# A change to a kernel

A Trainium2 kernel in raw Bass. Each change is traced through the code before it is run; then its result is given, and at the end why.

## The inputs

From the reference program:

~~~python
D_MODEL = 1024
BATCH = 1
SEQ = 512
DEPTH = 1
HEAD_DIM = 64
NA_HEADS = 8
NA_WIDTH = NA_HEADS * HEAD_DIM
NA_ROWS = 8
NA_COLS = 16
GRID_W = 64
DIL_PAIRS = ((128, 1), (512, 4), (2048, 16))
NB_GROUPS = len(DIL_PAIRS)
NB_HEADS_PER_GROUP = 4
NB_HEADS = NB_GROUPS * NB_HEADS_PER_GROUP
NB_WIDTH = NB_HEADS * HEAD_DIM
ALIBI_MAX_EXP = 8.0
LOCAL_QBLOCK = 64
D_FF = 2816
N_IN = 3 * NA_WIDTH + 3 * NB_WIDTH + 2 * D_MODEL
NORM_EPS = 1e-6
ATTN_SCALE = HEAD_DIM ** -0.5
DEPTH_2 = 2
PLE_DIM = 256
ROPE_THETA = 10000.0
EPS = 1e-6
NEG_INF = -1e30
A_HEADS = 8
A_KV_GROUPS = 2
A_CMP_LEN = 32
A_CMP_STRIDE = 16
A_CMP_HIDDEN = 256
A_SEL_LEN = 64
A_TOPK = 16
A_WINDOW = 512
A_Q_CHUNK = 128
A_FORCE_BONUS = 1e4
B_HEADS = 8
B_KV_HEADS = 2
B_WINDOW = 128
B_BLOCK = 128
C_HEADS = 8
C_Q_RANK = 256
C_KV_RANK = 256
C_NOPE = 64
C_ROPE = 32
C_V = 64
C_Q_BLOCK = 128
D_FF_2 = int(math.ceil(8 * D_MODEL / 3 / 256)) * 256
A_Q = A_HEADS * HEAD_DIM
A_KV = A_KV_GROUPS * HEAD_DIM
def setup_inputs(seed=0):
    out = dict(first_inputs(seed))
    for name, value in second_inputs(seed + 1).items():
        if name != "x":
            out[name + "_2"] = value
    return out
def setup_inputs(seed=0):
    import zlib
    import numpy as np
    out = dict(_drawn_inputs(seed))
    spreads = {}
    factors = {'ffn2_post_g': 3.46,
     'mix_norm_2': 4.234,
     'a_cmp_pos_k_2': 8.0,
     'b_sinks_2': 8.0,
     'c_q_norm_2': 8.0,
     'c_kv_norm_2': 8.0,
     'ple_norm_2': 7.033}
    for name, (base, spread) in spreads.items():
        noise = np.random.default_rng([zlib.crc32(name.encode()), seed]).standard_normal(out[name].shape)
        drawn = base * np.exp(spread * noise) if base else spread * noise
        out[name] = jnp.asarray(drawn.astype(out[name].dtype))
    for name, factor in factors.items():
        out[name] = (out[name] * factor).astype(out[name].dtype)
    return out
~~~

## The kernel

This version passes the check below. Parts that the changes do not touch are left out, as marked.

~~~python
from contextlib import ExitStack
import numpy as np
import concourse.bass as bass
from concourse import mybir
F32 = mybir.dt.float32
F32R = mybir.dt.float32r
I32 = mybir.dt.int32
ALU = mybir.AluOpType
ACT = mybir.ActivationFunctionType
AX = mybir.AxisListType.X
T = 512
DM = 1024
KC = 8
# ... lines 14 to 36 left out
LANDINGS = ([f"w{i}" for i in range(NRAW)] + [f"x{i}" for i in range(KC)] + ["g", "c"]
            + [f"m{i}" for i in range(NMISC)] + [f"h{i}" for i in range(NSWAP)] + [f"o{i}" for i in range(KC)])
# ... lines 39 to 69 left out
class Lane:
# ... lines 71 to 76 left out
    def wait_ge(self, *events):
        for ev in events:
            if ev is None or (self.dry and not isinstance(ev, list)):
                continue
            if isinstance(ev, list):
# ... lines 82 to 94 left out
class Ring:
# ... lines 96 to 108 left out
    def give(self, i, *events):
        self.free[i] = list(events)
        self.out.remove(i)
class Plan:
# ... lines 113 to 149 left out
        before = ("land", sem, self.landed[sem]) if sem in self.landed else None
# ... lines 151 to 159 left out
    def lay(self):
# ... lines 161 to 165 left out
        self.xT = t([128, KC, T], 0)
        self.hT = t([128, 2, KC, T], 16 * K, F32R)
        self.fT = t([128, KC, T], 16 * K)
# ... lines 169 to 172 left out
        self.gn = t([128, len(GAINS), KC], o)
        self.gcn = t([128, 8], o + 416)
        self.gh = t([128, 2, KC], o + 448)
# ... lines 176 to 190 left out
        self.acc_tok = None
# ... lines 192 to 201 left out
    def stream(self, ahead, on=("act", "dve")):
        u = len(self.units) - 1
        self.step("stream", load_to=u + ahead + 2, split_to=u + ahead, on=on)
# ... lines 205 to 213 left out
    def dense4(self, names, xs):
        got = [self.OB.take() for _ in names]
        us = [self.unit(name, m, 0, K, ahead=3 - k) for k, (name, m) in enumerate(names)]
        order = [(c, k) for c in range(KC - 2) for k in range(4)] + [(c, k) for k in range(4) for c in (KC - 2, KC - 1)]
        n = self.step("dense4", banks=[g[1] for g in got], bts=[g[2] for g in got], us=us, order=order,
                      xs=[xs(c) for c in range(KC)], load_to=us[3][0] + 4, split_to=us[3][0] + 2)
        self.stage()
        return [(g[0], g[1], (n, "pe", k)) for k, g in enumerate(got)]
    def turned(self):
        fs = list(self.turns)
        self.turns.clear()
        for fn in fs:
            fn()
    def stage(self):
        if self.queue:
            self.queue.pop(0)()
            if not self.factor_due:
                for fn in reversed(self.late):
                    fn()
                self.late.clear()
        self.turned()
    def split(self, hi, lo, src, *t):
        n = self.step("split", hi=hi, lo=lo, src=src, t=list(t))
        return [(n, "a"), (n, "d")]
    def square_in(self, src, first, *t, on="pool"):
        if first:
            n = self.step("square", src=src, q=None, f=self.acc_free, t=list(t))
            return (n, "a"), (n, "a")
        i, q, f = self.tmp.take()
        n = self.step("square", src=src, q=q, f=f, t=list(t), acc_t=self.acc_tok, on=on)
        self.tmp.give(i, (n, "p"))
        return (n, "p"), (n, "a")
    def rms(self, width, tok, dst, free, n=4, squares=(), summed=None):
        got, held = [], []
        summed = [] if summed is None else summed
        def first():
            b, bank, bt = self.PB.take()
            s = self.step("var", bank=bank, bt=bt, tok=tok, cols=n, width=width, v_free=self.v_free,
                          accs=squares or [[self.acc]])
            summed.append((s, "pe"))
            if not squares:
# ... lines 255 to 269 left out
    def gained(self, gi, c, *t):
        n = self.step("gain", gi=gi, c=c, t=list(t))
        return [(n, "a"), (n, "d")]
    def factor(self, n=4, behind=0):
        first, second, got = self.rms(DM, self.acc_tok, self.rstd[:], self.vec_now(), n=n)
# ... lines 275 to 284 left out
    def down(self, name, nk, xs, post, early=False, at=()):
        for m in range(KC):
# ... lines 287 to 289 left out
            parts = [(name, m, c0 * 128, list(range(c0, min(c0 + 8, nk)))) for c0 in range(0, nk, 8)]
            b, bank, tok = self.dense(parts, xs)
            if m == KC - 1 and early:
                self.stream(3)
            self.PB.give(b, *post(m, bank, tok))
    def add_post(self, free):
        ft = []
        def post(m, bank, tok):
            self.acc_tok, r = self.square_in(bank[:], m == 0, tok, on="dve" if m == KC - 1 else "pool")
# ... lines 299 to 340 left out
    def postnorm(self, gain, ft, xt, gi, product, store, n=4):
        first, second, got = self.rms(DM, self.acc_tok, self.rstd[:], self.vec_now())
        self.stream(4, on=("act",))
# ... lines 344 to 350 left out
        self.stream(4, on=("dve",))
        pt = product(3)
        store(3)
        new, ht = [], []
# ... lines 355 to 358 left out
        for c in range(KC):
            i, h, s = nxt
            b = (self.step("added", c=c, h=h, t=[(s, "h"), xt[c]]), "d")
            self.tmp.give(i, b)
            if c < KC - 1:
                nxt = normed(c + 1)
            ht.append(self.gained(gi, c, b, pt))
            new.append(b)
        for c in range(KC):
            self.acc_tok, r = self.square_in(self.xT[:, c, :], c == 0, new[c], on="dve")
            new[c] = [new[c], r]
        self.factor(n, behind=1)
        return new, ht
    def ffn(self, name, ht, hook=None, wide=False):
# ... lines 373 to 375 left out
        def gate_up(works, free):
            ws = []
            for j, ring, bg, g, tg, bu, u_, tu in works:
                i, s, f = self.tmp.take()
                ie, e1, fe = self.tmp.take()
                ws.append(dict(j=j, g=g, tg=tg, u=u_, tu=tu, s=s, f=f, e=e1, fe=fe, hi=hid[:, 0, j, :], lo=hid[:, 1, j, :],
                               slots=(i, ie)))
            n = self.step("swiglu", ws=ws, r=self.rf_tok, free=free)
            for W, (j, ring, bg, g, tg, bu, u_, tu) in zip(ws, works):
# ... lines 385 to 390 left out
        if wide:
            r = self.dense4([(name + "_g", 0), (name + "_u", 0), (name + "_g", 1), (name + "_u", 1)], self.hs(ht))
            j0 = 2
        for j in range(j0, FC):
            two = self.dense([(name + "_g", j, 0, list(range(8)))], self.hs(ht)) + self.dense(
                [(name + "_u", j, 0, list(range(8)))], self.hs(ht))
# ... lines 397 to 403 left out
    def attend(self, slots, fill=()):
# ... lines 405 to 408 left out
        for s in range(n + 2):
# ... lines 410 to 458 left out
            back, self.behind = self.behind, []
            for f in back:
# ... lines 461 to 483 left out
    def gates(self, name, ms, H):
        def one(m):
            ring = self.OB if self.inside and len(self.OB.out) + self.unopened < 3 else self.PB
            b, bank, tok = self.dense([(name, m, 0, list(range(8)))], H, ring=ring)
            def tangent():
                i, s, f = self.tmp.take()
                n = self.step("sigmoid", g=bank, tg=tok, s=s, f=f, r=self.rf_tok)
# ... lines 491 to 498 left out
    def batches(self, us):
# ... lines 500 to 511 left out
        return [list(two) for two in zip(*halves)]
# ... lines 513 to 522 left out
    def project(self, name, m, xs, dst, free, view=lambda a: a, M=128):
        return self.evacuate(self.PB, *self.dense([(name, m, 0, list(range(8)))], xs, M), dst, free, view=view, M=M)
# ... lines 525 to 535 left out
    def tokens_first(self, name, ncol, per, xs, dst, free, toks_of=None, nk=8, by=None):
# ... lines 537 to 539 left out
        for k0 in range(0, nk, per):
            u, wh, wl = self.unit(name, 0, k0 * ncol, per * ncol)
            ws = []
            for j in range(per):
                xh, xl, xt = xs(k0 + j)
                ws.append(dict(k=k0 + j, wh=wh[:, j * ncol:(j + 1) * ncol], wl=wl[:, j * ncol:(j + 1) * ncol], xt=xt,
# ... lines 546 to 553 left out
    def go(self):
# ... lines 555 to 560 left out
        xt = [self.landing(f"x{c}") for c in range(KC)]
# ... lines 562 to 565 left out
        ht = []
        for c in range(KC):
            ht.append(self.gained(0, c, xt[c]))
            if c == 0:
                self.step("stream", load_to=-1, split_to=0, on=("act", "dve"))
            self.acc_tok, r = self.square_in(self.xT[:, c, :], c == 0, xt[c])
        self.factor()
        xs = self.ffn("f1", ht, hook=self.rope_tables())
# ... lines 574 to 577 left out
        xt, ht = self.postnorm(lambda c: self.gh[:, 0, c:c + 1], ft, xt, 2, product, store)
        H = self.hs(ht)
# ... lines 580 to 726 left out
        mg = tile([128, 2, KC, T], RA + 40 * K, F32R)
        xs = self.merge(mg, fr, [
            ("ga", 0, [("bra", 0, list(range(4)))], lambda c: (oa[:, 0, c, :], oa[:, 1, c, :], oa_t)),
            ("gb", 0, [("brb", 0, list(range(6)))], lambda c: (ob[:, 0, c, :], ob[:, 1, c, :], ob_t[c]))], 4,
# ... lines 731 to 735 left out
        self.down("wo", KC, xs, post, early=True, at=((1, fetch), (4, halves)))
        xt, ht = self.postnorm(lambda c: self.gn[:, 3, c:c + 1], ft, xt, 4, product, store)
        xs = self.ffn("f2", ht, wide=True)
# ... lines 739 to 742 left out
        xt, ht = self.postnorm(lambda c: self.gh[:, 1, c:c + 1], ft, xt, 6, product, store)
        for L in range(2):
            xt, ht = self.layer(L, xt, ht)
        first, second, got = self.rms(DM, self.acc_tok, self.rstd[:], self.vec_now())
        first()
        second()
        for c in range(KC):
            i, h, f = tmp.take()
            n = self.step("final", c=c, h=h, f=f, r=got[0], t=xt[c])
# ... lines 752 to 788 left out
    def merge(self, mg, fr, branches, group, hooks=None, view=None):
        toks = [None] * KC
        back = Ring([self.tile([128, T], self.RA + (80 + 2 * i) * K) for i in range(4)])
        back.free = [[fr] for _ in range(4)]
        order = [(m0, n, m) for m0 in range(0, KC, group) for n in range(len(branches)) for m in range(m0, m0 + group)]
        got = []
        def fetch(j):
            if j < len(order):
                _, n, m = order[j]
                at, stored = self.gate_at[branches[n][0], branches[n][1] + m]
                i, g, f = back.take()
# ... lines 800 to 803 left out
        for j, (m0, n, m) in enumerate(order):
# ... lines 805 to 822 left out
            back.give(i, d)
# ... lines 824 to 839 left out
        before = ("land", sem, self.landed[sem]) if sem in self.landed else None
# ... lines 841 to 858 left out
    def layer(self, L, xt, ht):
# ... lines 860 to 862 left out
        H = self.hs(ht)
        fr = self.now()
        s_ = str(L)
# ... lines 866 to 882 left out
        def latents():
            summed = []
            low = tile([128, 4, T], RA + 24 * K)
            squares = [low[:, m, :] for m in range(4)]
            toks = [(self.step("copied", dst=squares[m], src=cf[:, m, :], t=[ct[m], fr], square=True), "a") for m in range(4)]
            first, second, got = self.rms(256, toks, rs2[:, 0, :], fr, squares=[squares[0:2], squares[2:4]], summed=summed)
            def last():
# ... lines 890 to 893 left out
                for m in range(4):
                    i, h, f = tmp.take()
                    k = self.step("scaled", h=h, src=cf[:, m, :], g=self.gcn[:, 4 * L + m:4 * L + m + 1], factor=rs2[:, m // 2, :],
# ... lines 897 to 905 left out
        def roped(name, m, dst, fr=fr, then=None):
            b, bank, tok = self.dense([(name, m, 0, list(range(8)))], H)
# ... lines 908 to 918 left out
        if L == 0:
# ... lines 920 to 927 left out
        def kpe():
            b, bank, tok = self.dense([("kpe" + s_, 0, 0, list(range(8)))], H)
# ... lines 930 to 1018 left out
        s_t = self.load(snk, D["sinks"][L], fr)
# ... lines 1020 to 1063 left out
        w2_t = self.load(w2[:], D["w2"][L], fr)
        p_t = self.load(pos[:], D["cpos"][L], fr)
# ... lines 1066 to 1068 left out
        def keys(kv):
# ... lines 1070 to 1080 left out
            else:
                b, bank, tok = self.dense([("kc" + s_, 1, 0, list(range(8)))], H)
# ... lines 1083 to 1162 left out
                    def cmp_scores(qt=qt):
                        b, bank, bt = OB.take()
                        i, S, f = tmp.take()
                        n = self.step("cmp_score", qt=qt, bank=bank, bt=bt, qq=qq, qt_=qt_, kcm=kcm, kc_t=kc_t, S=S, f=f,
                                      sgs=sgs, sgt=sgt)
                        OB.give(b, (n, "b"))
                        cmp_[qt] = (i, S, (n, "d"))
                    def cmp_turn(qt=qt):
                        i, S, d = cmp_[qt]
                        b, bank2, bt = PB.take()
                        ip, PT, f = tmp.take()
                        n = self.step("cmp_turn", S=S, t=d, bank=bank2, bt=bt, PT=PT, f=f)
                        tmp.give(i, (n, "pe"))
                        PB.give(b, (n, "d"))
                        cmp_[qt] = (ip, PT, (n, "d"))
                    def cmp_values(qt=qt):
                        ip, PT, d = cmp_[qt]
                        ob_ = OB.take()
                        n = self.step("cmp_value", PT=PT, t=d, bank=ob_[1], bt=ob_[2], bd=bd, vc_t=vc_t)
                        tmp.give(ip, (n, "pe"))
                        obk[qt] = ob_
                    def opn(kind=kind, h=h, f_=cmp_values):
                        if h == 0 and kind == 0:
                            f_()
                    def post(qt=qt, kind=kind, h=h, f_=cmp_scores, g_=cmp_turn):
                        if h == 0 and kind == 0:
                            g_(qt)
                        if h == 0 and kind == 1 and qt < 3:
                            f_(qt + 1)
                    if qt == 0 and kind == 0 and h == 0:
                        first_scores = cmp_scores
                    def done(tok, es, qt=qt, kind=kind, h=h):
                        if h != 7 or kind == 0:
                            return
                        w_ = self.split_out(oa, obk[qt][1], qt, tok)
                        OB.give(obk[qt][0], *w_)
                        oa_t.extend(w_)
                    def gate(n, qt=qt, kind=kind, h=h):
                        c = 3 * h + kind + 1
                        return sgs[:, qt, c:c + 3 * (n - 1) + 1:3], sgt
                    us.append(causal_units(
                        lambda h=h, qt=qt, p0=p0: qq[p0:p0 + 64, h % 4, qt * 128:(qt + 1) * 128],
                        lambda qt=qt, p0=p0, kk=kk: kk[p0:p0 + 64, 0:(qt + 1) * 128],
                        lambda h=h, kkt=kkt: [qt_[h % 4], kkt],
                        lambda h=h, qt=qt, kind=kind: [va[:, j, kind * 128 + (h // 4) * 64:kind * 128 + (h // 4) * 64 + 64]
                                                       for j in range(qt + 1)],
                        lambda: v_t, h, qt, 0.125, col, open=opn, post=post, done=done, most=4, add=True, gate=gate,
                        sms=columns(S_SM, col, 1), rss=columns(S_RS, col, 1),
                        o=lambda qt=qt, h=h: half_out(obk[qt][1], h), ot=lambda qt=qt: obk[qt][2]))
        opened[13]()
        first_scores()
        opened[14]()
        at = {1: 15, 4: 16, 7: 17, 10: 18, 13: 19, 16: 20, 19: 21, 22: 22, 23: 23}
        self.attend(self.batches(us), [[opened[at[i]]] if i in at else None for i in range(24)])
        fr = self.now()
        mg = tile([128, 2, KC, T], RA + 48 * K, F32R)
        r4 = list(range(4))
        xs = self.merge(mg, fr, [
            ("gate" + s_, 16, [("br2c" + s_, 0, r4)], lambda c: (oc[:, 0, c, :], oc[:, 1, c, :], oc_t)),
            ("gate" + s_, 8, [("br2b" + s_, 0, r4)], lambda c: (ob[:, 0, c, :], ob[:, 1, c, :], ob_t)),
            ("gate" + s_, 0, [("br2a" + s_, 0, r4)], lambda c: (oa[:, 0, c, :], oa[:, 1, c, :], oa_t))], 2)
        def residual(gi, xt):
            new, ht = [], []
            def post(m, bank, tok):
                n = self.step("plus", m=m, bank=bank, t=[tok, xt[m]])
                d = (n, "d")
                w_ = self.gained(gi, m, d)
                self.acc_tok, r = self.square_in(self.xT[:, m, :], m == 0, d)
                ht.append(w_)
                new.append([d, r, w_])
                return [d]
            return post, new, ht
        post, xt, ht = residual(7 + 3 * L, xt)
        self.down("wo2" + s_, KC, xs, post)
        self.factor()
        xs = self.ffn("f3" + s_, ht)
        post, xt, ht = residual(8 + 3 * L, xt)
        self.down("f3" + s_ + "_d", FC, xs, post)
        self.factor()
        H = self.hs(ht)
# ... lines 1243 to 1249 stand in the diff
                back[m] = (i, o, self.load(o[:], D["embeds"][8 * L + m], f, self.embedded[L, m]))
        def gate(m, bg, gb, tg):
            i, s, f = tmp.take()
            io, o, to = back[m]
            k = self.step("gated", g=gb, tg=tg, o=o, to=to, s=s, f=f, r=self.rf_tok, sum=None)
            PB.give(bg, (k, "g"))
# ... lines 1256 to 1263 stand in the diff
            bring(m + 2)
            bg, gb, tg = self.dense([("plg" + s_, m, 0, list(range(8)))], H)
            if L == 0 and m == 3:
# ... lines 1267 to 1283 stand in the diff
            self.factor()
        return xt, ht
S_NM, S_SM, S_RS = 0, 32, 64
WINDOWS = (0, 8, 24, 32)
def head_out(bank, h):
    return bank[64 * (h % 2):64 * (h % 2) + 64, (h // 2) * 128:(h // 2) * 128 + 128]
def half_out(bank, h):
    return bank[64 * (h // 4):64 * (h // 4) + 64, (h % 4) * 128:(h % 4) * 128 + 128]
def perm_tile(a, g, t):
    if g == 0:
        return a[:, t * 128:(t + 1) * 128]
    return a.rearrange("p (l r) -> p r l", r=4)[:, t, :]
def by_residue(a, g, t):
    if g > 0:
        return a[:, t * 128:(t + 1) * 128]
    return a.rearrange("p (r l) -> p l r", r=4)[:, 32 * t:32 * t + 32, :]
def perm_all(a, g):
    return a if g == 0 else a.rearrange("p (l r) -> p r l", r=4)
def residues(stm, bank, g, t):
    src = bank[0:4, 0:256].rearrange("p (k c) -> p k c", k=2)
    if g > 0:
        return [(stm[32 * t:32 * t + 4, 2 * g:2 * g + 2, :], src)]
    return [(stm[32 * r:32 * r + 4, 0:2, 32 * t:32 * t + 32], src[:, :, r:r + 125:4]) for r in range(4)]
def tensor(e, P):
    pe = e.eng
    def three(o, wh, wl, xh, xl, start, stop):
        pe.matmul(o, wh, xh, start=start, stop=False)
        pe.matmul(o, wh, xl, start=False, stop=False)
        return pe.matmul(o, wl, xh, start=False, stop=stop)
    for s in P.steps:
        kind, n = s["kind"], s["n"]
        if kind == "here":
            e.here((n, "pe"))
        elif kind == "dense":
            e.wait_ge(s["bt"])
            for i, (u, tiles) in enumerate(s["parts"]):
                if u is not None:
                    e.wait_ge(("hi", u), ("lo", u))
                for j, (wh, wl, xh, xl, xt) in enumerate(tiles):
                    e.wait_ge(xt)
                    end = j == len(tiles) - 1
                    ins = three(s["bank"], wh, wl, xh, xl, i == 0 and j == 0, end and i == len(s["parts"]) - 1)
                    if end:
                        e.then_inc(ins, "sums", ("used", u), (n, "pe"))
        elif kind == "dense4":
            for c, k in s["order"]:
                u = s["us"][k][0]
                xh, xl, xt = s["xs"][c]
                e.wait_ge(("hi", u), ("lo", u), xt, s["bts"][k])
                wh, wl = (w[:, c * 128:(c + 1) * 128] for w in s["us"][k][1:])
                ins = three(s["banks"][k][:], wh, wl, xh, xl, c == 0, c == KC - 1)
                if c == KC - 1:
                    e.then_inc(ins, "sums", ("used", u), (n, "pe", k))
        elif kind == "tokens":
            u = s["u"]
            e.wait_ge(("hi", u), ("lo", u))
            for i, w in enumerate(s["ws"]):
                e.wait_ge(w["xt"])
                first, last = w["k"] == 0, w["k"] == s["nk"] - 1
                for t in range(4):
                    e.wait_ge(s["bts"][t])
                    o = s["outs"][t]
                    pe.matmul(o, w["hh"][t], w["wh"], start=first, stop=False)
                    pe.matmul(o, w["hh"][t], w["wl"], start=False, stop=False)
                    ins = pe.matmul(o, w["hl"][t], w["wh"], start=False, stop=last)
                    if t == 3 and i == len(s["ws"]) - 1:
                        e.then_inc(ins, "sums", ("used", u), (n, "pe", t))
                    elif last:
                        e.then_inc(ins, "sums", (n, "pe", t))
        elif kind == "var":
            e.wait_ge(s["bt"], s["tok"], P.one_tok)
            for k, accs in enumerate(s["accs"]):
                for c in range(s["cols"]):
                    for i, acc in enumerate(accs):
                        a = acc[:, c * 128:(c + 1) * 128] if c < 4 else acc[:, c - 4:c - 4 + 509:4]
                        ins = pe.matmul(s["bank"][:, 4 * k + c:4 * k + c + 1], a, P.ones[:, 0:1], start=i == 0,
                                        stop=i == len(accs) - 1)
            e.then_inc(ins, "stats", (n, "pe"))
        elif kind == "rstd":
            e.wait_ge(s["bt"], (n, "d"), P.one_tok)
# ... lines 1364 to 1463 left out
def scalar(e, P):
# ... lines 1465 to 1474 left out
    for s in P.steps:
# ... lines 1476 to 1480 left out
        elif kind == "stream":
            if "act" in s["on"]:
# ... lines 1483 to 1494 left out
        elif kind == "gain":
            e.wait_ge(s["t"], P.g_tok)
            gi, c = s["gi"], s["c"]
            e.then_inc(act.activation(P.hT[:, 0, c, :], P.xT[:, c, :], ACT.Copy, scale=P.gn[:, gi, c:c + 1]), "acts", (n, "a"))
        elif kind == "square":
# ... lines 1500 to 1561 left out
        elif kind == "copied":
            e.wait_ge(s["t"])
            e.then_inc(act.activation(s["dst"], s["src"], ACT.Square if s.get("square") else ACT.Copy), "acts", (n, "a"))
# ... lines 1565 to 1585 left out
def vector(e, P):
# ... lines 1587 to 1597 left out
    for s in P.steps:
# ... lines 1599 to 1609 left out
        elif kind == "stream":
            if "dve" in s["on"]:
                rests(s)
        elif kind == "square":
            if s["q"] is not None and s["on"] == "dve":
                e.wait_ge((n, "a"), s["acc_t"])
                vec(dve.tensor_tensor(P.acc[:], P.acc[:], s["q"][:], ALU.add), (n, "p"))
        elif kind == "gain":
            gi, c = s["gi"], s["c"]
            e.wait_ge((n, "a"), s["t"], P.g_tok)
            vec(dve.scalar_tensor_tensor(P.hT[:, 1, c, :], P.xT[:, c, :], P.gn[:, gi, c:c + 1], P.hT[:, 0, c, :].bitcast(F32),
# ... lines 1621 to 1639 left out
        elif kind == "added":
            x = P.xT[:, s["c"], :]
            e.wait_ge(s["t"])
            vec(dve.tensor_tensor(x, x, s["h"][:], ALU.add), (n, "d"))
        elif kind == "swiglu":
            for w in s["ws"]:
                e.wait_ge(w["tg"], w["f"], s["r"])
# ... lines 1647 to 1737 left out
        elif kind == "gated":
            x = s["s"]
            e.wait_ge(s["tg"], s["r"], s["f"])
# ... lines 1741 to 1743 left out
        elif kind == "sigmoid":
            e.wait_ge(s["tg"], s["r"], s["f"])
# ... lines 1746 to 1871 left out
        elif kind == "plus":
            x = P.xT[:, s["m"], :]
            e.wait_ge(s["t"])
            vec(dve.tensor_tensor(x, x, s["bank"][:], ALU.add), (n, "d"))
        elif kind == "ple":
            x = P.xT[:, s["m"], :]
            e.wait_ge(s["t"])
            vec(dve.scalar_tensor_tensor(x, s["s"][:], 0.5, x, ALU.mult, ALU.add), (n, "d"))
        elif kind == "final":
            c = s["c"]
            e.wait_ge(s["f"], s["r"], s["t"])
            vec(dve.scalar_tensor_tensor(s["h"][:], P.xT[:, c, :], P.gn[:, 12, c:c + 1], P.rstd[:], ALU.mult, ALU.mult), (n, "d"))
def gpsimd(e, P):
    pool = e.eng
    for s in P.steps:
# ... lines 1887 to 1892 left out
        elif kind == "square":
            if s["q"] is not None and s["on"] == "pool":
# ... lines 1895 to 1906 left out
def sync(e, P):
# ... lines 1908 to 1916 left out
    for s in P.steps:
        kind, n = s["kind"], s["n"]
        if kind == "begin":
            sp.dma_start(P.gn[:], P.D["gains"]).then_inc(e.sems["g"], 16)
            for c in range(KC):
                sp.dma_start(P.xT[:, c, :], P.D["xT"][:, c, :]).then_inc(e.sems[f"x{c}"], 16)
# ... lines 1923 to 2028 left out
def kernel(**inputs):
# ... lines 2030 to 2033 left out
    A["xT"] = _rows(I["x"][0])
# ... lines 2035 to 2040 left out
    A["gains"] = np.ascontiguousarray(np.stack(gains).reshape(len(GAINS), KC, 128).transpose(2, 0, 1))
# ... lines 2042 to 2099 left out
    out = nc.dram_tensor("out_0", (KC, 128, T), F32, kind="ExternalOutput").ap()
# ... lines 2101 to 2104 left out
~~~

## The check

Each version is built for the chip and then run in the instruction-level simulator with its race detector on. The run must end, and the outputs must be finite and agree with the reference within bounds. A version can fail by a data race, a semaphore race, a deadlock, NaN or inf, wrong values, a read of memory that it has not written, or a refusal by the build. The simulator fills memory that was never written with NaN and refuses most reads of bytes that still belong to an earlier tile.

## Change 1, to the kernel above

~~~diff
--- before.py
+++ after.py
@@ -1243,7 +1243,11 @@
         fr = self.now()
         if L == 0:
             fetch, halves, product, store = self.embed(1, 4, RA, RA + 8 * K, fr, raw_at=RA + 16 * K)
-        new, back = [], {}
+        new, back, due, ht = [], {}, [], []
+        def squares():
+            for f in due:
+                f()
+            due.clear()
         def bring(m):
             if m < KC:
                 i, o, f = tmp.take()
@@ -1256,8 +1260,11 @@
             tmp.give(io, (k, "o"))
             n = self.step("ple", m=m, s=s, t=[(k, "o"), xt[m]])
             tmp.give(i, (n, "d"))
-            self.acc_tok, r = self.square_in(self.xT[:, m, :], m == 0, (n, "d"), on="dve" if m == KC - 1 else "pool")
-            new.append([(n, "d"), r])
+            new.append([(n, "d")])
+            def square():
+                self.acc_tok, r = self.square_in(self.xT[:, m, :], m == 0, (n, "d"), on="dve" if m == KC - 1 else "pool")
+                new[m].append(r)
+            due.append(square)
         bring(0)
         bring(1)
         for m in range(KC):
@@ -1267,17 +1274,21 @@
                 fetch()
             if L == 0 and m == 5:
                 halves()
+            squares()
             if L == 0 and m == KC - 1:
                 for j in range(4):
                     product(j)
+                ht = [self.gained(9, c, list(new[c]), tg) for c in range(3)]
             if self.factor_due:
                 self.late.append(lambda a=(m, bg, gb, tg): gate(*a))
             else:
                 gate(m, bg, gb, tg)
         xt = new
-        ht = []
+        if L == 1:
+            squares()
         if L == 0:
-            ht = [self.gained(9, c, xt[c], tg) for c in range(KC)]
+            ht += [self.gained(9, c, list(xt[c]), tg) for c in range(3, KC)]
+            squares()
             xt = [[a, b] for a, b in zip(xt, ht)]
             for j in range(4):
                 store(j)
~~~

### Trace

1. Hunks in order.
 - Hunk 1: `new, back, due, ht = [], {}, [], []` adds the list `due`, moves the reset of `ht` ahead of the loop, and adds a flush function `squares()`.
 - Hunk 2: `gate` appends `[(n, "d")]` only. Its `square_in` call moves into a closure `square` put on `due`. It touches `acc`, `acc_tok`, `tmp` slots and `xT`.
 - Hunk 3: `squares()` is called in each trip after `fetch`/`halves`. At m = 7 of layer 0, gains 0..2 are issued after the products and before `gate(7)`. They write `hT[:, :, 0..2, :]`.
 - Hunk 3, tail: L = 1 flushes after the loop. L = 0 issues gains 3..7, flushes, then zips.
 No new tile, shape, bank or semaphore name appears.

2. Early reset of `ht`. Does the loop still need the old list? The denses take `H`, and `H = self.hs(ht)` runs before the reset. The name is rebound to a new list and the old object is not cleared, so tokens held through `H` survive. For L = 1 the returned `ht` is empty in both versions. Closed by `H = self.hs(ht)`.

3. Closure capture. Could `square` see a later `m` or `n`? `m` is a parameter of `gate`, and `n = self.step("ple", ...)` is local to that call, so each closure has its own pair. `r` is local to `square`, and `new` is the layer's list, never rebound before the last flush (`xt = new` only adds a name). `xt[m]` inside `gate` still means the residual's list, because `xt = new` comes after the loop.

4. Order of gates, since `new[m].append(r)` indexes by m while `new.append` goes by call order. Late gates run by `for fn in reversed(self.late)`. With gates 0 and 1 both late, gate 1 would run first and `new` would be permuted. The old code would then have issued the accumulating square of m = 1 before the initialising square of m = 0, which overwrites `acc`, losing one of eight chunks of the sum. The factor's queue is set in lines left out. The old call needs gate 0 first for a correct sum and gate order 0..7 for `new.append`, and the diff does not alter when gates run: `squares()` adds no dense and no stage. So in-order gates stay in order, and `new[m]` is the right entry.

5. Trips.
 - m = 0: dense 0, `due` empty, gate 0 is late or direct.
 - m = 1: dense 1 (whose stage may run gate 0), then `squares()` runs square 0 with `first` true, and `new[0]` gets its `r`. Gate 1 follows.
 - m = 4: dense 4, then square 3 with `acc_t` equal to square 2's `(n, "p")`. Gate 4 follows.
 - m = 7: dense 7, square 6, the products, gains 0..2, gate 7. Square 7 stays in `due`.
 - After the loop: L = 1 runs square 7. L = 0 runs gains 3..7, then square 7 with `on="dve"`, waiting `(n, "a")` and square 6's Pool token.
 Eight squares run in order 0..7, each once, because `due.clear()` follows each flush.

6. Accumulator. Does square 0 overwrite `acc` while the previous statistics matmul still reads it? It passes `f=self.acc_free`, read when `square_in` is called. That call now comes at the same point or later in the plan, so it can only see a newer value. At the far end, `self.factor()` for L = 0 is after the flush, so `self.acc_tok` is square 7's. For L = 1, `self.rms(DM, self.acc_tok, ...)` in `go` also follows its flush.

7. `tmp` slots. Square m-1 now takes a slot while `back` holds m, m+1 and m+2: three held plus one. Gate m itself holds those three plus its `s`, also four, and a gate 0 run inside dense 1 holds back slots 0..3 plus `s`, five. The peak is not raised. `self.tmp.give(i, (n, "p"))` returns the slot inside the call, so the next taker waits for the Pool or DVE add.

8. Mutable token lists. `new[c]` grows after being handed out: could a step come to wait on a later step, a deadlock? Square 7 appends to `new[7]` after gain 7 is planned. Gain 7 received `list(xt[c])`, a copy without `r`, and gains 0..2 received `list(new[c])`. Without the copy, ACT would have waited in gain 7 for its own later square. The copies close this.

9. Data reads of the early gains. Gain c reads `xT[:, c, :]`, written by `ple` on DVE. `new[0..2]` hold `(n, "d")` of gates 0..2, all issued by then. ACT waits `s["t"]`; DVE waits `(n, "a"), s["t"]`. Gain 7 waits `(n, "d")` of gate 7. No gain needs the square's token: both only read `xT`.

10. Overwriting `hT` by gains 0..2. Its reader is the eight `plg` denses. The `tg` in the comprehension is the layer's variable, just bound by dense 7, so it is the token `(n, "pe")` attached to that dense's last matmul. The Trainium skill's PSUM page says matmuls complete in program order and that an increment on the matmul itself fires at completion, so denses 0..6 are covered. The old call waited for the same token.
 Does gate 7 still need `hT`? `gated` is handed `gb`, `o`, `s` and the factor token, not `hT`. Could the products read `hT`? Their body is left out. They precede the gains in both versions, and the old gains carried no product token either; `embed` is given `RA`, `RA + 8 * K` and `RA + 16 * K`. The printed lines give no alias.

11. Cyclic waits across engines. In the new order DVE and ACT do gain 0..2 and then gate 7; both depend on dense 7, which PE issues before the products. The tokens handed to gains 0..2 name only dense 7, gates 0..2 and squares 0..2, all earlier steps. Every new wait points back in the plan, so no cycle forms.

12. Next writers of `xT` and readers of `hT`. After the flush, `xt = [[a, b] for a, b in zip(xt, ht)]`: `a` is `new[c]`, now with `r` in all eight entries, and `ht` has 3 + 5 = 8 entries in order 0..7. Later writes to `xT` wait for ple, square and both halves of the gain. For L = 1, all `new[c]` are complete before `return xt, ht`, and `final` only reads `xT`.

13. Legality. Operands of gain, square and ple are unchanged, and no space grows.

14. Weighing. No fault was found. The riskiest new access is the write of `hT[:, :, 0..2, :]` before gate 7, ordered by `tg`; next is the growing list, closed by `list(xt[c])`. The residual doubt is in the unseen bodies of `embed` and the factor queue. The forecast is that the version passes with the same values.

Verdict before the run: it passes the check (chance of passing: 90 in 100).

### Result

The version passed the check. It also gave the right result on a Trainium2 chip.

## Why change 1 passed

A near version deadlocked:

~~~text
DeadlockException: Deadlock detected!
simulate(): machine quiescent with 8 timeline(s) still parked — deadlock:
  Core 0: ACT waits for an instruction of its own.
  Core 0: ACT is stuck at I-6167 (Activation, kernel.py:1509): s_acts (Sem107) is 644 and must be >= 646. ACT I-6167 (Activation, kernel.py:1509) would add 1, but ACT is stuck at it; 297 more instructions would add to it.
  Core 0: PE is stuck at I-25041 (EventSemaphore, just before kernel.py:1321): s_acts (Sem107) is 644 and must be >= 645. ACT I-6167 (Activation, kernel.py:1509) would add 1, but ACT is stuck at it; 297 more instructions would add to it.
[cut]
~~~

From that version to this one:

~~~diff
--- before.py
+++ after.py
@@ -1279,5 +1279,5 @@
                 for j in range(4):
                     product(j)
-                ht = [self.gained(9, c, new[c], tg) for c in range(3)]
+                ht = [self.gained(9, c, list(new[c]), tg) for c in range(3)]
             if self.factor_due:
                 self.late.append(lambda a=(m, bg, gb, tg): gate(*a))
@@ -1288,5 +1288,5 @@
             squares()
         if L == 0:
-            ht += [self.gained(9, c, xt[c], tg) for c in range(3, KC)]
+            ht += [self.gained(9, c, list(xt[c]), tg) for c in range(3, KC)]
             squares()
             xt = [[a, b] for a, b in zip(xt, ht)]
~~~

The place most likely to break is gain 7 of layer 0. `gained` keeps `t=list(t)`, which copies only the outer list; the inner `new[c]` stays shared. Waits are read when the engine programs are emitted, after planning, so whatever is appended later also counts. `squares()` after the loop runs the closure for m = 7, and `new[m].append(r)` adds that square's ACT token to `new[7]`. `list(xt[c])` in the tail freezes the list before that, so on ACT gain 7 waits only for its ple, for `tg` and for the loaded gain vectors (`P.g_tok`).

The near version passed `xt[c]` itself. ACT then had to wait, before gain 7, for a square queued behind it on ACT. The message fits: `s_acts` is 644, the stuck activation would make 645, and the square planned next would make 646, the value awaited. PE waits for 645, the gain itself. The message names no chunk; gain 7 is likely, since only `new[7]` grows after its gain is planned.

The copy for gains 0 to 2 is not what prevents this: their squares had already been flushed by then, and those lists do not grow again.

The deciding rule comes from the code: a step holds its token lists by reference. The message agrees. On the chip this version gave the right result; the near version on a chip is not run.

The trace in hindsight. The forecast was right. Step 8 decided it: it asked whether a growing list could make a step wait on a later one, and named gain 7 and "its own later square", which the near version's run fits. Steps 4 and 5 rested on left-out lines: when the late gates run, and whether two could be late together and be run reversed. Step 10 left open whether the products touch `hT`. Its remark that the printed lines give no alias holds only for the areas given to `embed`: `lay` puts `hT` and `fT` at the same offset, `16 * K`, though no printed line shows the products touching `fT`. The pass and the right result on the chip show no failure from either. Step 14 ranked the `hT` write first and the growing list second; the near version's failure lay in the second.

To carry over. When a change defers a call that appends tokens to a list already handed to planned steps, check for each step whether it holds that list or a copy, and whether the appended token comes later on the same engine.
